# A change to a kernel

A Trainium2 kernel in raw Bass. Each change is traced through the code before it is run; then its result is given, and at the end why.

## The inputs

From the reference program:

~~~python
D_MODEL = 1024
BATCH = 1
SEQ = 1024
DEPTH = 1
GRID_W = 64
CTX_LEN = 256
HEAD_DIM = 64
W_SC = D_MODEL // 4
W_NA = D_MODEL // 2
NA_HEADS = W_NA // HEAD_DIM
W_CF = D_MODEL // 4
D_MIX = W_SC + W_NA + W_CF
SC_K = 3
CF_K = 31
NA_ROWS = 8
NA_COLS = 16
NORM_EPS = 1e-6
LN_EPS = 1e-5
PROJ_SIZES = [W_SC] * 4 + [W_NA] * 4 + [W_CF] * 3
PROJ_SPLITS = [int(s) for s in np.cumsum(PROJ_SIZES)[:-1]]
D_PROJ = int(sum(PROJ_SIZES))
_first_inputs = first_inputs
_narrow_inputs = first_inputs
A_HEADS = 4
A_HEAD_DIM = 64
A_WIDTH = A_HEADS * A_HEAD_DIM
IDX_HEADS = 4
IDX_DIM = 64
TOPK_MAX = 256
B_GROUPS = 4
B_WIDTH = 256
B_GROUP_DIM = B_WIDTH // B_GROUPS
CHUNK = 128
C_HEADS = 4
C_HEAD_DIM = 32
C_V_DIM = 2 * C_HEAD_DIM
C_WIDTH = C_HEADS * C_V_DIM
N_BRANCH = 3
D_FF = 4 * D_MODEL
Q_BLOCK = 128
EPS = 1e-6
NEG = -1e30
N_IN = sum(IN_SIZES)
_first_inputs_2 = second_inputs
_narrow_inputs_2 = second_inputs
BRANCH_WIDTH = 512
ATTN_HEADS = 8
ATTN_KV_HEADS = 2
WINDOW = 128
def setup_inputs(seed=0):
    out = dict(first_inputs(seed))
    for name, value in second_inputs(seed + 1).items():
        if name != "x":
            out[name + "_2"] = value
    for name, value in third_inputs(seed + 2).items():
        if name != "x":
            out[name + "_3"] = value
    return out
def setup_inputs(seed=0):
    import zlib
    import numpy as np
    out = dict(_drawn_inputs(seed))
    spreads = {}
    factors = {'ctx': 8.0, 'c_ctx': 8.0, 'diff_lambda_2': 26.744, 'attn_sinks_3': 6.074, 'ssd_D_3': 7.962}
    for name, (base, spread) in spreads.items():
        noise = np.random.default_rng([zlib.crc32(name.encode()), seed]).standard_normal(out[name].shape)
        drawn = base * np.exp(spread * noise) if base else spread * noise
        out[name] = __import__('jax').numpy.asarray(drawn.astype(out[name].dtype))
    for name, factor in factors.items():
        out[name] = (out[name] * factor).astype(out[name].dtype)
    return out
~~~

## The kernel

This version passes the check below. Parts that the changes do not touch are left out, as marked.

~~~python
from contextlib import ExitStack
from itertools import chain
import numpy as np
import concourse.bass as bass
from concourse import mybir
ALU = mybir.AluOpType
ACT = mybir.ActivationFunctionType
F32 = mybir.dt.float32
BF16 = mybir.dt.bfloat16
I32 = mybir.dt.int32
F32R = mybir.dt.float32r
AX = mybir.AxisListType.X
NEG = -1.0e30
D = 1024
S = 1024
NT = 8
KT = 8
class Lane:
    def __init__(self, e, sem, passed, chunks=None):
        self.e, self.sem, self.passed, self.chunks = e, sem, passed, chunks
        self.n, self.prev = 0, None
    def wait_ge(self, sem, value):
        if self.passed.get(sem.num, 0) < value:
            self.e.wait_ge(sem, value)
            self.passed[sem.num] = value
    def own(self):
        if self.prev is not None:
            self.wait_ge(*self.prev)
# ... lines 29 to 31 left out
    def step(self):
        self.n += 1
        self.prev = (self.sem, self.n)
        return self.sem, 1
    def give(self, sig):
        sig.n += 1
        self.prev = (sig.sem, sig.n)
        return sig.sem, 1
# ... lines 40 to 45 left out
        self.prev = u.free
# ... lines 47 to 53 left out
    def at(self, k):
        return self.sem, self.base + k
# ... lines 56 to 68 left out
        self.before, self.free = (bank.s_free, bank.uses - 1), (bank.s_free, bank.uses)
# ... lines 70 to 74 left out
        self.banks, self.at = list(banks), 0
# ... lines 76 to 78 left out
        self.at = (i + 1) % len(self.banks)
# ... lines 80 to 82 left out
        self.slot, self.buf, self.w, self.src, self.there, self.before = slot, buf, view, src, there, before
# ... lines 84 to 87 left out
        self.before = [b for i in slots for b in p.slast[i]]
        self.there = [p.expect(f"slot_{i}") for i in slots]
        use, free = p.closes + 2 * len(p.announced), max([b.closed for b in self.before])
        self.at = max(p.chunks[-1].at if p.chunks else 0, min(use, max(free + 1, use - 3)))
        p.nsplit += len(slots)
        self.count, self.done, self.closed = p.nsplit, None, None
# ... lines 94 to 104 left out
class Prog:
# ... lines 106 to 110 left out
        engines = {"T": nc.tensor, "V": nc.vector, "A": nc.scalar, "G": nc.gpsimd}
# ... lines 112 to 115 left out
        self.lanes = [{k: Lane(e, None if k == "T" else self.sem(f"{names[k]}_{strand}"), passed[k], chunks[k])
                       for k, e in engines.items()} for strand in ("first", "second", "third")]
# ... lines 118 to 122 left out
    def sig(self, name):
        old = self.signals.get(name)
        self.signals[name] = Signal(self.sem(name), old.n if old else 0)
        return self.signals[name]
# ... lines 127 to 131 left out
    def sb(self, ctx, shape, dt=F32):
        self.n += 1
        place = -(-self.nc.sbuf_base // 32) * 32
        buf = ctx.enter_context(self.nc.sbuf_tensor(f"t{self.n}", shape, dt))
        self.places[buf.name] = place
        return buf
    def rounded(self, buf, shape, skip=0, dt=F32R):
        self.n += 1
        return self.nc.alloc_sbuf_tensor_at(f"t{self.n}", shape, dt, offset=self.places[buf.name] + skip)
# ... lines 141 to 145 left out
    def weight(self, src, kt, cols):
# ... lines 147 to 243 left out
def mm(T, out, pairs, start=True, stop=True):
# ... lines 245 to 277 left out
def rest(n):
    for _ in range(n):
        yield
def pe_section_T(p, s, T, name, src, cols, ready, hT=None, kt=KT, w=None):
# ... lines 282 to 299 left out
def pe_section_N(p, s, T, name, src, cols, ready, kt=KT, w=None):
# ... lines 301 to 315 left out
def pe_split_T(p, s, T, name, src, cols, ready, h=None):
    h = h or p.h
    for c in range((cols + 127) // 128):
        n = min(128, cols - c * 128)
        w = p.chunk(src[:, c * 128:c * 128 + n], KT, n)
        for q in range(2):
            u = s.U[name, c, q] = p.g.next()
            T.wait_ge(*u.before)
            T.wait_ge(*p.s_wlow.at(w.count))
# ... lines 325 to 336 left out
def pe_split_N(p, s, T, name, src, cols, ready, h=None):
    h, w = h or p.h, p.chunk(src, KT, cols)
    for t in range(NT):
        u = s.U[name, t] = p.g.next()
        T.wait_ge(*u.before)
        T.wait_ge(*p.s_wlow.at(w.count))
# ... lines 343 to 367 left out
def pool_splits(p, G):
    for c in due(p, G):
        n = c.size()
        for q, i in enumerate(c.slots):
            G.wait_ge(*p.s_whigh.at(c.count - len(c.slots) + q + 1))
# ... lines 373 to 392 left out
def on_section_T(s, name, cols, empty):
    for c in range((cols + 127) // 128):
        for h in range(2):
            yield from rest(KT - 1)
            empty(c, h, s.U[name, c, h])
            yield
def on_section_N(s, name, empty):
    for t in range(NT):
        yield from rest(KT // 2 - 1)
# ... lines 402 to 407 left out
class Norm:
    def __init__(self, p, name, n, x, ready, junk, bufs, dest, g=None, last_g=None, loaded=(), wait=(), pair=False,
# ... lines 410 to 412 left out
        self.g, self.last_g, self.loaded, self.wait, self.pair = g, last_g, loaded, wait, pair
        self.after = after
        self.steps = 5 if last_g is not None else 3
        self.U, self.K = {}, {}
        of = "context" if after is not None else "norm"
        self.s_sq2, self.s_root2, self.s_scaled = [p.sig(f"{of}_{x}") for x in ("squares", "root", "scaled")]
        if last_g is not None:
            self.s_sq1, self.s_root1, self.s_x = p.sig("last_squares"), p.sig("last_root"), p.sig("last_scaled")
        if pair:
            self.s_high = p.sig("norm_high")
# ... lines 423 to 439 left out
def dve_norm(N, t, k, p, V):
    v, x = V.e, N.x[:, t, :]
    if N.last_g is not None and k == 1:
# ... lines 443 to 445 left out
    if k == N.steps - 2:
# ... lines 447 to 451 left out
        elif N.after is not None:
            V.wait_ge(*N.after.U[N.after.n - 2 + t, 1].full)
        if N.g is None:
# ... lines 455 to 466 left out
def act_norm(N, t, k, p, A):
    a, x = A.e, N.x[:, t, :]
    if N.last_g is not None and k == 0:
# ... lines 470 to 472 left out
        a.activation(N.junk, x, ACT.Square, accum_out=p.sm[:, t:t + 1]).then_inc(*A.give(N.s_sq1))
    if k == N.steps - 3:
        if N.last_g is not None:
# ... lines 476 to 480 left out
        a.activation(N.junk, x, ACT.Square, accum_out=p.sm[:, 8 + t:9 + t]).then_inc(*A.give(N.s_sq2))
# ... lines 482 to 488 left out
def pool_norm(N, t, k, p, G):
    if N.last_g is not None and k == 0:
# ... lines 491 to 501 left out
class Branches:
    def __init__(self, p, order, kt, cols, gate_src, weight_src, outs):
# ... lines 504 to 506 left out
        self.s_high, self.s_rest, self.s_parts = p.sig("branch_high"), p.sig("first_branch_rest"), p.sig("branch_parts")
# ... lines 508 to 513 left out
    def sum(self, p, m, bufs):
# ... lines 515 to 517 left out
        self.s_gate, self.s_sum = p.sig("gate"), p.sig("branch_added")
# ... lines 519 to 523 left out
    def sum_split(self, p, mlow, mhigh):
        self.mlow, self.mhigh = mlow, mhigh
        self.s_mhigh, self.s_mparts = p.sig("sum_high"), p.sig("sum_parts")
# ... lines 527 to 538 left out
def rest_of_gates(gates):
    yield from rest(len(gates) * 2 * KT)
# ... lines 541 to 555 left out
def pool_gates(p, G, gates):
    for g in gates:
        for h in range(2):
            yield from rest(KT - 1)
# ... lines 560 to 567 left out
def pe_products(p, B, T):
    def rows(i, w, ks):
        ch, br, h, c = B.pieces[i]
        n, hs, u = B.order.index(br), slice(h * 512, h * 512 + 512), B.U[i]
# ... lines 572 to 576 left out
    for i, (ch, br, h, c) in enumerate(B.pieces):
        if (h, c) == (0, 0):
            w = p.chunk(B.weight_src(br, ch), B.kt, B.cols)
        if i == 0:
            T.wait_ge(*p.s_wlow.at(w.count))
# ... lines 582 to 585 left out
        elif i >= 4:
            B.U[i] = p.g.next()
            T.wait_ge(*B.U[i].before)
            T.wait_ge(*p.s_wlow.at(w.count))
# ... lines 590 to 595 left out
def dve_products(p, B, V, split_sum):
# ... lines 597 to 602 left out
    def sum_left(i):
        if split_sum and i in B.whole:
            V.wait_ge(*B.s_mhigh.at(B.whole.index(i) + 1))
# ... lines 606 to 649 left out
def sp_products(p, B, SP, beside):
    n, per = len(B.bufs), 2 * B.cols // 128
    for i, (ch, br, h, c) in enumerate(B.pieces):
        j = (B.order.index(br) * 8 + ch * (B.cols // 128) + c) * 2 + h
# ... lines 654 to 668 left out
    off, at = {}, 0
# ... lines 670 to 675 left out
    at, m = p.off[name]
# ... lines 677 to 679 left out
def block1(p):
    with ExitStack() as c1:
        s = Stage()
        s.qT, s.kT = [p.sb(c1, [128, 4, S]) for _ in range(2)]
        s.vv, s.gg = [p.sb(c1, [128, NT, 512]) for _ in range(2)]
        s.aT, s.cT = [p.sb(c1, [128, 2, S]) for _ in range(2)]
# ... lines 686 to 703 left out
def modulate(p, s, c2):
# ... lines 705 to 710 left out
    s.s_silu, s.s_csb, s.s_ab = p.sig("silu_c"), p.sig("c_over_columns"), p.sig("scale_and_shift")
# ... lines 712 to 720 left out
def pe_modulate(p, s, T):
    T.wait_ge(*p.t_const)
    cs2 = s.cs[:, :].rearrange("p (w k) -> p k w", w=2)
    for i in range(8):
        s.N.round(i, pe_norm, p, T)
        w = p.weight(p.a["w_ada"][0, :, i * 256:i * 256 + 256], KT, 256)
# ... lines 727 to 745 left out
def dve_modulate(p, s, V):
# ... lines 747 to 750 left out
    v.tensor_copy(s.csb[:, :, :], s.cs[:, 0:8].unsqueeze(2).broadcast_to([128, 8, 128])).then_inc(*V.give(s.s_csb))
# ... lines 752 to 762 left out
    bv = vec(p, "b_ada")[:, 0:16].unsqueeze(2).broadcast_to([128, 16, 2])
# ... lines 764 to 777 left out
def act_modulate(p, s, A):
# ... lines 779 to 793 left out
    for w, x in ((0, p.hT), (1, s.hcT)):
        for k in range(1, KT, 2):
            a.activation(x[:, k, :], x[:, k, :], ACT.Identity, scale=s.ab[:, 2 * w, k:k + 1],
                         bias=s.ab[:, 2 * w + 1, k:k + 1]).then_inc(*A.step())
# ... lines 798 to 817 left out
def pe_project1(p, s, T):
# ... lines 819 to 821 left out
    for ch in range(2):
        w = p.weight(win[:, 1536 + ch * 256:1792 + ch * 256], KT, 256)
# ... lines 824 to 830 left out
    for ch in range(2):
        w = p.weight(win[:, 2048 + ch * 256:2304 + ch * 256], KT, 256)
# ... lines 833 to 864 left out
def act_project1(p, s, A):
    a = A.e
    for ch in range(2):
        for c in range(2):
            u = s.U[f"q{ch}", c, 0]
            A.wait_ge(*u.full)
            a.activation(half(s.qT, ch * 2 + c, 0), u.x[:, :], ACT.Copy, scale=0.125).then_inc(*A.free(u))
# ... lines 872 to 900 left out
def mix1(p, s, c2):
# ... lines 902 to 908 left out
    s.s_max, s.s_osb = p.sig("row_max"), p.sig("attention_out")
    s.s_conv, s.s_free = p.sig("short_conv_done"), p.sig("gate_used")
    s.s_taps, s.s_act, s.s_cf = p.sig("taps_done"), p.sig("conformer_squares"), p.sig("conformer_silu")
# ... lines 912 to 934 left out
def pe_attention1(p, s, T):
# ... lines 936 to 939 left out
    for n in range(64):
# ... lines 941 to 943 left out
        P, PT = s.pb[n % 2], s.pt[n % 2]
# ... lines 945 to 947 left out
        turn(p, T, ua, [P[:, b * 128:b * 128 + 128] for b in range(4)]).then_inc(*T.fill(ua))
        ub = s.U["turn_b", n] = p.g.next()
        T.wait_ge(*ub.before)
        ins = turn(p, T, ub, [P[:, nw + b * 128:nw + b * 128 + 128] for b in range(2)])
        if nw > 512:
            ins = T.e.transpose(ub.x[0:64, 256:384], P[:, 512:576], p.ident[:, :])
# ... lines 954 to 959 left out
        cols = slice(h * 64, h * 64 + 64)
# ... lines 961 to 978 left out
def dve_scores1(p, s, V, n):
# ... lines 980 to 987 left out
    bias = s.tb[:, h, slot:slot + nw // 64, :].rearrange("p s c -> p (s c)")
    v.tensor_tensor(x[:, 0:nw], x[:, 0:nw], bias, ALU.add).then_inc(*V.step())
# ... lines 990 to 1032 left out
def act_scores1(p, s, A, n):
# ... lines 1034 to 1040 left out
    A.e.activation(s.pb[n % 2][:, 0:nw + 256], u.x[:, 0:nw + 256], ACT.Exp, bias=s.mx[:, n % 16:n % 16 + 1],
                   accum_out=s.sums[:, n % 16:n % 16 + 1]).then_inc(*A.free(u))
# ... lines 1043 to 1071 left out
def pe_gates1(p, s, T):
    for ch in range(4):
        w = p.weight(p.a["w_ada"][0, :, 2 * D + ch * 256:2 * D + ch * 256 + 256], KT, 256)
# ... lines 1075 to 1084 left out
def pe_branches1(p, s, T):
# ... lines 1086 to 1095 left out
    yield from both(rest(60), gates(), 1.0)
# ... lines 1097 to 1107 left out
def dve_branches1(p, s, V):
# ... lines 1109 to 1111 left out
    for ch in range(4):
        yield from rest(KT // 2 - 1)
# ... lines 1114 to 1125 left out
    for c in range(2):
        v.tensor_scalar(aT[:, c, :], u_[:, c, :], w[:, 1, c:c + 1], None, ALU.mult).then_inc(*V.step())
        V.own()
        v.scalar_tensor_tensor(aT[:, c, 1:S], u_[:, c, 0:S - 1], w[:, 0, c:c + 1], aT[:, c, 1:S],
                               ALU.mult, ALU.add).then_inc(*V.step())
        V.own()
        v.scalar_tensor_tensor(aT[:, c, 0:S - 1], u_[:, c, 1:S], w[:, 2, c:c + 1], aT[:, c, 0:S - 1],
# ... lines 1133 to 1144 left out
    def taps():
        V.own()
        for c in range(2):
# ... lines 1148 to 1150 left out
            for k in range(31):
# ... lines 1152 to 1154 left out
                lo, hi = max(0, -sh), min(S, S - sh)
# ... lines 1156 to 1187 left out
def act_branches1(p, s, A):
    a, u_ = A.e, s.t1024
    yield from rest(4 * (KT // 2))
# ... lines 1191 to 1210 left out
    yield from both(rest(60), gates(), 1.0)
    for h in range(2):
# ... lines 1213 to 1219 left out
        for c in range(2):
            x = half(s.cT, c, h)
            a.activation(x, x, ACT.Silu, scale=vec(p, "ln_cf_g")[:, c:c + 1],
                         bias=vec(p, "ln_cf_b")[:, c:c + 1]).then_inc(*(A.give(s.s_cf) if c else A.step()))
        yield
    yield from on_section_T(s, "cg", 256, gate(ACT.Silu, lambda c, h: [s.K["cg", 0, h]] if c else []))
class AddOut:
    def __init__(self, p, operands, wh, src, begin, t_x, gate=None):
        self.src, self.begin, self.t_x, self.gate = src, begin, t_x, gate
        self.operands = [(m, p.rounded(m, m.shape), hi) for m, hi in operands]
        self.pairs = [(hi[:, k, :], lo[:, k, :]) for m, lo, hi in self.operands for k in range(m.shape[1])]
        self.ahead = [p.weight(src[:, ch * 256:ch * 256 + 256], KT, 256) for ch in range(4)]
        self.lows = [p.rounded(w.buf, [128, KT, 256]) for w in self.ahead]
        self.highs = [*wh, wh[0], p.rounded(self.ahead[0].buf, [128, KT, 256])]
        self.U, self.K = {}, {}
        self.s_whigh, self.s_w = p.sig("out_weight_high"), p.sig("out_weight_parts")
        self.s_thigh, self.s_tile = p.sig("out_tile_high"), p.sig("out_tile_parts")
PASSES = ((0,), (1,), (2, 3))
def pe_add_out(p, o, T, after):
    T.all_of(o.begin)
    for chs in PASSES:
        for t in range(NT):
            ts = slice(t * 128, t * 128 + 128)
# ... lines 1243 to 1256 left out
def dve_add_out(p, o, V, after):
    v = V.e
    def weight(ch):
# ... lines 1260 to 1262 left out
    def tile(t):
        ts = slice(t * 128, t * 128 + 128)
# ... lines 1265 to 1269 left out
    weight(0)
# ... lines 1271 to 1273 left out
    for chs in PASSES:
        for t in range(NT):
            for ch in chs:
                if ch == 0:
                    if t + 2 < NT:
                        tile(t + 2)
                    if t == 3:
                        weight(1)
                elif ch == 1 and t < 2:
                    weight(2 + t)
# ... lines 1284 to 1286 left out
                if o.gate is None:
# ... lines 1288 to 1300 left out
def act_add_out(p, o, A, after):
    a = A.e
    def weight(ch):
# ... lines 1304 to 1307 left out
    def tile(t):
        ts = slice(t * 128, t * 128 + 128)
# ... lines 1310 to 1313 left out
    weight(0)
    tile(0)
    tile(1)
    for t in range(2, NT):
        tile(t)
        if t == 5:
            weight(1)
    weight(2)
    weight(3)
    for t in range(NT):
        after(t)
def out1(p, s, c2):
# ... lines 1326 to 1331 left out
    high = [p.rounded(s.gg, [128, 2, S]), p.rounded(s.vv, [128, 4, S]), p.rounded(s.gg, [128, 2, S], 8 * S)]
    o = AddOut(p, list(zip((s.aT, s.qT, s.cT), high)), (w0, p.rounded(p.hT, [128, KT, 256])), p.a["w_out"][0],
               s.begin, t_x, (s.gate, s.tmp))
    t_spill = [p.expect(f"x{t}") for t in range(NT)]
    p.h = (tiled(p.rounded(p.hT, [128, KT, S])), p.rounded(p.xt, [128, NT, KT, 128]).rearrange("p t k c -> p k t c"))
# ... lines 1337 to 1369 left out
BATCHES = ((2, 3, 4), (5, 6, 7))
# ... lines 1371 to 1386 left out
def block2(p, th):
# ... lines 1388 to 1391 left out
    with ExitStack() as c1:
        s.aqT, s.iqT, s.cqT, s.ckT, s.ybT = [p.sb(c1, [128, 2, S]) for _ in range(5)]
# ... lines 1394 to 1400 left out
    p.hh, p.hl = p.rounded(p.hT, [128, KT, S]), p.sb(p.ctx, [128, KT, S], F32R)
    return mlp(p, mT, s.begin)
def mix2(p, s, c2):
# ... lines 1404 to 1406 left out
    s.kiT = p.sb(c2, [128, S])
    s.rb = [p.sb(c2, [128, 512]) for _ in range(2)]
    select_buffers(p, s, c2)
    s.P1 = [p.sb(c2, [128, S]) for _ in range(2)]
    P2 = p.sb(c2, [128, 2, S])
# ... lines 1412 to 1430 left out
    B.parts(*([[y[:, k, :] for k in range(2)] for y in ys] for ys in (
        (s.aqT, s.ybT, s.cqT), [p.rounded(y, [128, 2, S]) for y in (s.aqT, s.ybT, s.cqT)],
        [p.rounded(y, [128, 2, S]) for y in (s.iqT, P2, s.ckT)])))
    s.s_ws, s.s_lam = p.sig("sgu_weights_masked"), p.sig("lambda_exp")
    s.s_kroot, s.s_knormed = p.sig("key_roots"), p.sig("keys_normed")
    s.s_p, s.s_sq, s.s_out = p.sig("difference"), p.sig("root_of_squares"), p.sig("attention_out")
    s.s_vroot, s.s_vnormed, s.s_sgu = p.sig("gate_roots"), p.sig("gate_normed"), p.sig("gated_units")
    one, two, three_ = p.lanes
    pe_mix2(p, s, one["T"], two["T"], three_["T"])
    for br in (1, 2):
        p.announce(B.weight_src(br, 0), 2, 512)
    dve_mix2(p, s, one["V"], two["V"], three_["V"])
    act_mix2(p, s, one["A"], two["A"], three_["A"])
    pool_mix2(p, s, one["G"], two["G"], three_["G"])
    sp_mix2(p, s, p.sp)
def finish_branches2(p, s):
    B, one = s.B, p.lanes[0]
    p.g = Ring([*p.pg, p.po])
    B.sum(p, p.xt, [b[:, :] for b in s.gs + s.rb])
# ... lines 1450 to 1454 left out
def pe_turn_weights(p, s, T, key, P, nblk):
    s.parts[key] = []
    for g in range(0, nblk, 4):
# ... lines 1458 to 1460 left out
        turn(p, T, u, [P[:, (g + b) * 128:(g + b) * 128 + 128] for b in range(m)]).then_inc(*T.fill(u))
# ... lines 1462 to 1470 left out
def pe_times_values(p, s, T, key, po, out, values, last):
    g, n = 0, len(s.parts[key])
    for j, (i, m, u) in enumerate(s.parts[key]):
        T.wait_ge(*u.free)
        PT = s.pt[i % len(s.pt)]
# ... lines 1476 to 1486 left out
    th, win, flags = s.th, s.win, set()
# ... lines 1488 to 1504 left out
def selected(flags, n):
    if n % 4 == 0 and n >= 8:
        yield from until(flags, ("index", n // 4))
def picking(batch, flags):
    yield from rest(2 + 31 * len(batch))
    for i in batch:
        yield from rest(2)
        flags.add(("index", i))
        yield
def index_units(batch):
    return [(i, k0, min(512, (i + 1) * 128 - k0), h) for i in batch for k0 in range(0, (i + 1) * 128, 512)
            for h in range(4)]
def pe_index2(p, s, T, flags):
    T.wait_ge(*s.U["iq", 1, 1].free)
    T.wait_ge(*s.U["kt", 1].free)
    for batch in BATCHES:
        for i, k0, m, h in index_units(batch):
            hp = 64 * (h % 2)
            u = s.U["index", i, k0, h] = p.g.next()
            T.wait_ge(*u.before)
            mm(T, u.x[:, 0:m], [(s.iqT[hp:hp + 64, h // 2, i * 128:i * 128 + 128], s.kiT[hp:hp + 64, k0:k0 + m])]
               ).then_inc(*T.fill(u))
            yield
        yield from picking(batch, flags)
# ... lines 1529 to 1569 left out
def pe_filler2(p, s, T, flags):
    th, win = s.th, s.win
    yield from pe_split_N(p, s, T, "sv", win[:, 1348:1604], 256, th)
    yield from both(rest(NT), pe_split_N(p, s, T, "su", win[:, 1092:1348], 256, th), 4.0)
# ... lines 1574 to 1656 left out
        v.tensor_copy(s.kn[:, t, 64:128], s.kn[:, t, 0:64]).then_inc(*V.give(s.s_knormed))
    for name, dst in (("cq", s.cqT), ("ck", s.ckT)):
        for c in range(2):
            u = s.U[name, c, 0]
            V.wait_ge(*u.full)
            if name == "cq":
                v.tensor_scalar(half(dst, c, 0), u.x[:, :], 32.0 ** -0.5, None, ALU.mult).then_inc(*V.free(u))
            else:
                v.tensor_copy(half(dst, c, 0), u.x[:, :]).then_inc(*V.free(u))
    for t in range(0, NT, 2):
        u = s.U["cv", t]
        V.wait_ge(*u.full)
        v.tensor_copy(s.cv[:, t, :], u.x[:, 0:256]).then_inc(*V.free(u))
    flags = set()
    attention = chain(dve_diff2(p, s, Vd), until(flags, "av"), dve_attend2(p, s, Vd, flags))
    beside = chain(dve_filler2(p, s, Vf, flags), rest_of_gates(range(24)))
    run(both(dve_index2(p, s, V, flags), both(attention, beside, R2), R1))
def select_buffers(p, s, c2):
    q = s.q = Stage()
    s.sc = {i: p.sb(c2, [128, (i + 1) * 128]) for i in range(2, NT)}
# ... lines 1677 to 1688 stand in the diff
def pool_select_consts(s, G):
    q = s.q
    for b in range(31):
        G.e.memset(q.bits[:, b:b + 1], 1 << b).then_inc(*G.step())
    for i in range(2, NT):
        G.e.memset(q.least[:, i - 2:i - 1], float((i + 1) * 128 - TOP + 1)).then_inc(*G.step())
        G.e.memset(q.span[:, i - 2:i - 1], float(2 * TOP - 1 - (i + 1) * 128)).then_inc(
            *(G.step() if i < NT - 1 else G.give(q.s_consts)))
def dve_index2(p, s, V, flags):
    v = V.e
    V.wait_ge(*s.U["kt", 1].full)
    n = 0
    for x, batch in enumerate(BATCHES):
        for i, k0, m, h in index_units(batch):
            sc, r, wt = s.sc[i][:, k0:k0 + m], s.rb[n % 2][:, 0:m], s.iw[:, i, h:h + 1]
            V.wait_ge(*s.U["index", i, k0, h].free)
            V.own()
            if h == 0:
                v.tensor_scalar(sc, r, wt, None, ALU.mult).then_inc(*V.step())
            else:
                v.scalar_tensor_tensor(sc, r, wt, sc, ALU.mult, ALU.add).then_inc(*V.step())
            s.K["score", n] = V.prev
            n += 1
            if h == 3 and k0 + m == (i + 1) * 128:
                dg = s.sc[i][:, k0 + m - 128:k0 + m]
                V.own()
                v.tensor_tensor(dg, dg, p.tri[:, :], ALU.add).then_inc(*V.step())
            yield
        yield from dve_threshold(s, V, x)
        yield from dve_picked(s, V, x, flags)
def dve_count(s, V, x, i, than, op):
    q = s.q
    k = len(q.written)
    if k >= 2:
        V.wait_ge(*q.written[k - 2])
    V.e.tensor_scalar(q.unread[x][k % 2][:, 0:(i + 1) * 128], s.sc[i][:, :], than, 0.0, op, ALU.add,
                      accum_out=q.count[:, i - 2:i - 1]).then_inc(*V.step())
    q.written.append(V.prev)
def dve_threshold(s, V, x):
    v, q, batch, g = V.e, s.q, BATCHES[x], slice(3 * x, 3 * x + 3)
    V.wait_ge(*q.s_consts.at(1))
    V.own()
    for i in batch:
        dve_count(s, V, x, i, 0.0, ALU.is_ge)
    v.memset(q.P[:, g], 0.0).then_inc(*V.step())
    V.own()
    v.tensor_scalar(q.T[:, g], q.count[:, g], float(TOP), None, ALU.is_ge).then_inc(*V.step())
    V.own()
    v.tensor_scalar(q.sign[:, g], q.T[:, g], 2.0, -1.0, ALU.mult, ALU.add).then_inc(*V.step())
    signed = V.prev
    v.tensor_tensor(q.span[:, g], q.span[:, g], q.T[:, g], ALU.mult).then_inc(*V.step())
    V.own()
    v.tensor_tensor(q.least[:, g], q.least[:, g], q.span[:, g], ALU.add).then_inc(*V.step())
    yield
# ... lines 1743 to 1769 stand in the diff
        c, nk, sc = i - 2, (i + 1) * 128, s.sc[i][:, :]
        T, need, (tie, rank) = q.T[:, c:c + 1], q.need[:, c:c + 1], [b[:, 0:nk] for b in q.ties[x]]
        V.own()
        v.tensor_scalar(sc, sc, q.sign[:, c:c + 1], None, ALU.mult).then_inc(*V.step())
        V.own()
        dve_count(s, V, x, i, T, ALU.is_gt)
        counted = V.prev
        v.tensor_scalar(tie, sc, T, None, ALU.is_equal).then_inc(*V.step())
        tied = V.prev
        yield
        V.wait_ge(*counted)
        v.tensor_scalar(need, q.count[:, c:c + 1], -1.0, float(TOP), ALU.mult, ALU.add).then_inc(*V.step())
        V.wait_ge(*tied)
        v.tensor_tensor_scan(rank, tie, tie, 0.0, ALU.add, ALU.max).then_inc(*V.step())
        yield
        V.own()
        v.scalar_tensor_tensor(tie, rank, need, tie, ALU.is_gt, ALU.mult).then_inc(*V.step())
        V.own()
        v.scalar_tensor_tensor(s.notsel[i][:, :], sc, T, tie, ALU.is_lt, ALU.add).then_inc(*V.step())
        flags.add(("index", i))
# ... lines 1790 to 1914 left out
def act_mix2(p, s, A, Ad, Af):
# ... lines 1916 to 1921 left out
    for c in range(2):
        for h in range(2):
            u = s.U["iq", c, h]
            A.wait_ge(*u.full)
            a.activation(half(s.iqT, c, h), u.x[:, :], ACT.Copy, scale=0.125).then_inc(*A.free(u))
            closed(p, A, act_splits)
    for g in range(2):
        u = s.U["kt", g]
        A.wait_ge(*u.full)
        a.activation(s.kiT[:, g * 512:g * 512 + 512], u.x[:, :], ACT.Identity, scale=vec(p, "idx_g")[:, 0:1],
                     bias=vec(p, "idx_b")[:, 0:1]).then_inc(*A.free(u))
    for name, dst in (("cq", s.cqT), ("ck", s.ckT)):
        for c in range(2):
# ... lines 1935 to 1937 left out
            a.activation(half(dst, c, 1), u.x[:, :], ACT.Copy, scale=32.0 ** -0.5 if name == "cq" else 1.0
# ... lines 1939 to 1941 left out
        u = s.U["cv", t]
        A.wait_ge(*u.full)
        a.activation(s.cv[:, t, :], u.x[:, 0:256], ACT.Copy).then_inc(*A.free(u))
        if t % 4 == 3:
            closed(p, A, act_splits)
    flags = set()
    attention = chain(act_diff2(p, s, Ad), until(flags, "av"), act_attend2(p, s, Ad, flags))
    beside = chain(act_filler2(p, s, Af, flags), act_gates(p, s.B, Af, range(24)))
    run(both(act_index2(p, s, A, flags), both(attention, beside, R2), R1))
    for br in (1, 2):
        run(act_high_parts(s.B, A, br, range(2)))
def act_index2(p, s, A, flags):
    n = 0
    for batch in BATCHES:
        for i, k0, m, h in index_units(batch):
            u = s.U["index", i, k0, h]
            A.wait_ge(*u.full)
            if n >= 2:
                A.wait_ge(*s.K["score", n - 2])
# ... lines 1961 to 1967 stand in the diff
        u = s.U["diff", n, c]
        m = s.mx[:, (n % 2) * 4 + c:(n % 2) * 4 + c + 1]
        A.wait_ge(*s.K["diff_max", n, c])
        if n >= 2:
            A.wait_ge(*(s.K["diff_p", n - 2] if c else s.p1_done[n - 2]))
        A.e.activation((s.P2 if c else s.P1)[n % 2][:, 0:nk], u.x[:, 0:nk], ACT.Exp, bias=m,
                       accum_out=(s.s2 if c else s.s1)[:, n % 8:n % 8 + 1]).then_inc(*A.free(u))
def act_diff2(p, s, A):
    act_diff_scores(p, s, A, 0)
    yield
    for n in range(4 * NT):
        i, h = n // 4, n % 4
        yield
        act_turned(s, A, ("diff", n))
        yield
        if n + 1 < 4 * NT:
            act_diff_scores(p, s, A, n + 1)
            yield
        yield
# ... lines 1987 to 1996 left out
def act_filler2(p, s, A, flags):
# ... lines 1998 to 2004 left out
    yield from both(rest(NT), on_split_N(p, s, "su", A, gelu(s.u), act_splits), 4.0)
# ... lines 2006 to 2010 left out
    def copy(dst, scale):
        def empty(c, h, u):
            A.wait_ge(*u.full)
            a.activation(half(dst, c, h), u.x[:, :], ACT.Copy, scale=scale).then_inc(*A.free(u))
# ... lines 2015 to 2022 left out
def act_attend_scores(p, s, A, n):
# ... lines 2024 to 2026 left out
    A.e.activation(s.P1[n % 2][:, 0:nk], u.x[:, 0:nk], ACT.Exp, bias=s.amx[:, n % 8:n % 8 + 1],
                   accum_out=s.asum[:, n % 8:n % 8 + 1]).then_inc(*A.free(u))
# ... lines 2029 to 2048 left out
def pool_mix2(p, s, G, Gd, Gf):
    G.all_of(s.begin)
    G.all_of(s.t_c)
    G.e.affine_select(out=s.wsT[:, :, :], in_=s.wsT[:, :, :], compare_op=ALU.is_ge, fill=0.0, base=0,
# ... lines 2053 to 2060 left out
    flags = set()
    def index():
        for batch in BATCHES:
            yield from rest(len(index_units(batch)))
            yield from picking(batch, flags)
# ... lines 2066 to 2078 left out
    run(both(index(), both(attention, beside, R2), R1))
# ... lines 2080 to 2098 left out
def pool_filler2(p, s, G, flags):
# ... lines 2100 to 2110 left out
    yield from rest(NT)
# ... lines 2112 to 2126 left out
def mlp(p, mT, begin):
    with ExitStack() as c1:
        s = Stage()
        s.begin, s.mT = begin, mT
        s.hh, s.hl = p.sb(c1, [128, 8, S], F32R), p.hl
        one = p.lanes[0]
        with ExitStack() as c2:
            g, junk, b0, b1 = [p.sb(c2, [128, D]) for _ in range(4)]
            hi, w0 = [p.sb(c2, [128, KT, n], F32R) for n in (S, 256)]
            t_g, t_x = p.expect("z0"), [p.expect(f"x{t}") for t in range(NT)]
            o = AddOut(p, [(mT, hi)], (w0, p.rounded(s.hh, [128, KT, 256])), p.a["w_out_2"][0], begin, t_x)
# ... lines 2138 to 2156 left out
        s.ah, s.al = [p.sb(c1, [128, 4, S], F32R) for _ in range(2)]
# ... lines 2158 to 2161 left out
        for f in range(8):
            s.chunks += [(p.weight(p.a["w_ff1_2"][0, :, f * 512 + c * 256:f * 512 + c * 256 + 256], 8, 256), 8)
                         for c in range(2)]
            s.chunks += [(p.weight(p.a["w_ff2_2"][0, f * 512:f * 512 + 512, c * 512:c * 512 + 512], 4, 512), 4)
                         for c in range(2)]
        s.t_g = [p.expect("z0"), p.expect("z1")]
        s.rows = [p.rounded(s.hh, [128, 8, S], 0, F32)[:, q, :] for q in range(5)]
        s.t_spill = [p.expect("z2") for _ in range(NT)]
        s.used = {}
        s.s_high, s.s_split, s.s_act = p.sig("mlp_weight_high"), p.sig("mlp_weight_parts"), p.sig("mlp_act_parts")
# ... lines 2172 to 2187 left out
def pe_mlp(p, s, T):
    T.all_of(s.begin)
    for f in range(8):
        for c in range(4):
# ... lines 2192 to 2194 left out
            for h in range(2):
                hs = slice(h * 512, h * 512 + 512)
# ... lines 2197 to 2203 left out
        for cs in ((0, 1, 2, 3),) if f == 7 else ((0,), (1,), (2,), (3,)):
            for t in range(NT):
                ts = slice(t * 128, t * 128 + 128)
# ... lines 2207 to 2221 left out
    s.N.finish(pe_norm, p, T, beside=lambda t: pe_early(p, s.N, t, T))
# ... lines 2223 to 2226 left out
def pe_early(p, N, t, T):
    e = p.early
    T.wait_ge(*e.u.before)
    T.wait_ge(*p.s_wlow.at(e.w.count))
# ... lines 2231 to 2342 left out
        self.place, self.at = place, 0
# ... lines 2344 to 2352 left out
def block3(p, out, th):
    with ExitStack() as c1:
# ... lines 2355 to 2359 left out
        s.yA, s.yC, s.gs = take(4, S), take(4, S), [take(512) for _ in range(4)]
        s.room, s.rest = room, room[:, take.at:22784]
# ... lines 2362 to 2367 left out
        one, two = p.lanes[0], p.lanes[1]
# ... lines 2369 to 2375 left out
        run(both(pe_window(p, s.w, s, one["T"]), pe_gates(p, B, two["T"], GATES[0], th), Q1))
# ... lines 2377 to 2379 left out
        run(both(act_window(p, s.w, s, one["A"]), act_gates(p, B, two["A"], GATES[0]), Q1))
        run(both(pool_window(p, s.w, s, one["G"]), pool_gates(p, two["G"], GATES[0]), Q1))
# ... lines 2382 to 2390 left out
        run(both(pe_ssd(p, s.d, s, one["T"]), pe_gates(p, B, two["T"], GATES[1], th), Q2))
# ... lines 2392 to 2394 left out
        run(both(act_ssd(p, s.d, s, one["A"]), act_gates(p, B, two["A"], GATES[1]), Q2))
        run(both(pool_ssd(p, s.d, s, one["G"]), pool_gates(p, two["G"], GATES[1]), Q2))
# ... lines 2397 to 2399 left out
        ke = p.rounded(p.xt, [128, 2, S], 6144 * 4)
        B.parts([[y[:, k, :] for k in range(4)] for y in (s.yA, s.g.yT, s.yC)],
                [[p.rounded(s.room, [128, 4, S], q * 4)[:, k, :] for k in range(4)] for q in (0, 10240, 4096)],
# ... lines 2403 to 2411 left out
        run(both(pe_gla(p, s.g, s, one["T"]), pe_gates(p, B, two["T"], GATES[2], th), Q3))
# ... lines 2413 to 2415 left out
        run(both(act_gla(p, s.g, s, one["A"]), gates_and_parts(p, B, two["A"]), Q3))
        run(both(pool_gla(p, s.g, s, one["G"]), chain(pool_gates(p, two["G"], GATES[2][:4]),
                                                          pool_first_rest(B, two["G"], range(2)),
                                                          pool_gates(p, two["G"], GATES[2][4:]),
                                                          pool_first_rest(B, two["G"], range(2, 4))), Q3))
# ... lines 2421 to 2426 left out
def finish_branches(p, s):
    B, one = s.B, p.lanes[0]
    s.mT = s.rest[:, 4096:12288].rearrange("p (k s) -> p k s", s=S)
    B.sum(p, s.mT, s.gs)
    B.sum_split(p, p.rounded(s.room, [128, KT, S], (10240 + 4096) * 4), p.rounded(p.xt, [128, KT, S]))
    s.x = [p.rounded(p.hl, [128, KT, S], 0, F32)[:, 4 + t, :] for t in range(4)] + [p.hT[:, t, :] for t in range(4)]
# ... lines 2433 to 2460 left out
def pe_out3(p, B, o, T, ch):
    w = p.chunk(p.a["w_out_3"][0][:, ch * 256:ch * 256 + 256], KT, 256)
    def rows(t, ks):
        ts = slice(t * 128, t * 128 + 128)
# ... lines 2465 to 2468 left out
    T.wait_ge(*p.s_wlow.at(w.count))
# ... lines 2470 to 2535 left out
def pe_window(p, w, s, T):
# ... lines 2537 to 2541 left out
    for n in range(2 * NT):
# ... lines 2543 to 2549 left out
        P = w.pb[n % 2]
        T.wait_ge(*w.U["band", n].free)
        for b0 in range(0, 4 * nb, 4):
            u = p.g.next()
            T.wait_ge(*u.before)
            turn(p, T, u, [P[:, (b0 + b) * 128:(b0 + b) * 128 + 128] for b in range(4)]).then_inc(*T.fill(u))
# ... lines 2556 to 2633 left out
def dve_window_prepare(p, w, s, V):
# ... lines 2635 to 2666 left out
    for g in range(3 * NT):
        yield from rest(KT // 2 - 1)
# ... lines 2669 to 2673 left out
def dve_window(p, w, s, V):
# ... lines 2675 to 2678 left out
    for n in range(2 * NT):
# ... lines 2680 to 2690 left out
        yield from rest(len(w.parts[n]))
# ... lines 2692 to 2730 left out
def act_window_prepare(p, w, s, A):
# ... lines 2732 to 2763 left out
    for g in range(3 * NT):
        yield from rest(KT // 2 - 1)
# ... lines 2766 to 2774 left out
def act_window(p, w, s, A):
# ... lines 2776 to 2781 left out
    for n in range(2 * NT):
# ... lines 2783 to 2790 left out
        yield from rest(len(w.parts[n]))
# ... lines 2792 to 2802 left out
def act_band(w, A, n):
    a, t = A.e, n // 2
    nk, u, P = (256 if t else 128), w.U["band", n], w.pb[n % 2]
# ... lines 2806 to 2810 left out
    for e4 in range(4):
        a.activation(P[:, e4 * nk:e4 * nk + nk], s3[:, SLOT[e4], :], ACT.Exp, bias=m[:, e4:e4 + 1],
                     accum_out=sums[:, e4:e4 + 1]).then_inc(*(A.free(u) if e4 == 3 else A.step()))
    a.activation(e, e, ACT.Exp).then_inc(*A.give(w.s_sink))
def pool_window_prepare(p, w, s, G):
# ... lines 2816 to 2820 left out
    for g in range(3 * NT):
        yield from rest(KT // 2 - 1)
# ... lines 2823 to 2830 left out
def pool_masks(w, G):
# ... lines 2832 to 2834 left out
    g.affine_select(out=w.msk[:, :], in_=w.msk[:, :], compare_op=ALU.is_ge, fill=NEG, base=-1,
                    pattern=[[1, 256]], channel_multiplier=-1).then_inc(*G.step())
    G.own()
    g.affine_select(out=w.msk[:, :], in_=w.msk[:, :], compare_op=ALU.is_ge, fill=NEG, base=128,
                    pattern=[[-1, 256]], channel_multiplier=1).then_inc(*G.give(w.s_msk))
def pool_window(p, w, s, G):
    pool_splits(p, G)
    yield
    for n in range(2 * NT):
        yield from rest(2 * len(w.parts[n]) + (n + 2 < 2 * NT))
# ... lines 2845 to 2857 left out
def window_setup(p, s):
    take = Places(s.rest)
    w = s.w = Stage()
    w.kT, w.av = take(2, S), take(NT, 128)
    w.cc, w.sn, w.cck, w.snk3 = [take(NT, 64) for _ in range(4)]
    w.pb = [take(S) for _ in range(2)]
# ... lines 2864 to 2870 left out
    w.s_msk, w.s_abs, w.s_sin, w.s_root = p.sig("band_mask"), p.sig("angle_abs"), p.sig("angle_sin"), p.sig("rope_root")
    w.s_rot, w.s_sink, w.s_osb = p.sig("rotated"), p.sig("sink_exp"), p.sig("attention_out")
    w.parts, w.pt_done, w.pb_done = {}, [], []
def ssd_setup(p, s):
    take = Places(s.rest)
# ... lines 2876 to 2879 left out
    d.raw = [take(S) for _ in range(2)]
# ... lines 2881 to 2885 left out
    d.acs = take(S)[0:8, :]
# ... lines 2887 to 2897 left out
    d.s_msk, d.s_zero, d.s_conv, d.s_exp, d.s_ln, d.s_col = (p.sig("chunk_mask"), p.sig("state_zero"), p.sig("conv_silu"),
                                                           p.sig("dt_exp"), p.sig("dt_ln"), p.sig("a_exp"))
    d.s_ea, d.s_acs, d.s_dec, d.s_een, d.s_decay, d.s_xd, d.s_cb = (
        p.sig("decay_exp"), p.sig("dt_scan"), p.sig("chunk_decay"), p.sig("end_decay"), p.sig("decays"),
        p.sig("x_decayed"), p.sig("scores_decayed"))
    d.s_state, d.s_skip, d.s_gated, d.s_root, d.s_y = (p.sig("state"), p.sig("skip"), p.sig("gated"), p.sig("ssd_root"),
                                                      p.sig("ssd_out"))
# ... lines 2905 to 2931 left out
def pe_ssd(p, d, s, T):
# ... lines 2933 to 2936 left out
    def front(t):
        tl = slice(t * 128, t * 128 + 128)
        u = d.U["decay", t] = p.s.next()
        T.wait_ge(*u.before)
        for h in range(8):
            ins = mm(T, u.x[:, h * 128:h * 128 + 128],
                     [(p.ident[0:8, h:h + 1].broadcast_to([8, 128]), d.acs[:, tl])])
# ... lines 2944 to 3006 left out
def dve_ssd_prepare(p, d, s, V):
# ... lines 3008 to 3016 left out
    def conv(tile):
# ... lines 3018 to 3023 left out
        for k in range(3):
            sh = 3 - k
            V.own()
            v.scalar_tensor_tensor(y[:, sh:S], r[:, 0:S - sh], w[:, k, tile:tile + 1], y[:, sh:S],
                                   ALU.mult, ALU.add).then_inc(*V.step())
        d.K["conv", tile] = V.prev
    for tile in range(8):
        for h in range(2):
            yield from rest(KT - 1)
# ... lines 3033 to 3046 left out
    v.memset(d.seg[:, 0:S:64], 0.0).then_inc(*V.step())
# ... lines 3048 to 3146 left out
def act_ssd_prepare(p, d, s, A):
# ... lines 3148 to 3155 left out
    for tile in range(8):
        yield from rest(KT - 1)
        closed(p, A, act_splits)
        yield
        yield from rest(KT - 1)
# ... lines 3161 to 3171 left out
    def dt(c, h, u):
        hs = slice(h * 512, h * 512 + 512)
        A.wait_ge(*u.full)
        a.activation(d.x[:, hs], u.x[0:8, :], ACT.Identity, bias=d.col[:, 0:1]).then_inc(*A.free(u))
# ... lines 3176 to 3181 left out
    a.activation(d.l, d.l, ACT.Exp, scale=-1.0).then_inc(*A.give(d.s_exp))
# ... lines 3183 to 3195 left out
def act_ssd(p, d, s, A):
# ... lines 3197 to 3199 left out
    def front(t):
# ... lines 3201 to 3211 left out
        for h in range(8):
            a.activation(dcy[:, h, :], s3[:, h, :], ACT.Exp, bias=nak[:, h:h + 1]
# ... lines 3214 to 3221 left out
    for t in range(NT):
# ... lines 3223 to 3233 left out
        for g in range(2):
            x = slice(g * 256, g * 256 + 256)
            a.activation(d.tm[:, x], d.ys[t % 2][:, x], ACT.Square, accum_out=d.rms[:, g:g + 1]).then_inc(*A.step())
# ... lines 3237 to 3300 left out
    g.at = [take(4, 128) for _ in range(2)]
# ... lines 3302 to 3388 left out
def act_gla_prepare(p, g, s, A):
# ... lines 3390 to 3413 left out
    for cc in range(2):
        for h in range(2):
            u = g.U["up", cc, h]
            A.wait_ge(*u.full)
            a.activation(half(g.bcm, cc, h), u.x[:, :], ACT.Identity, bias=bg[:, cc:cc + 1]).then_inc(*A.free(u))
# ... lines 3419 to 3425 left out
    a.activation(g.ki, g.ki, ACT.Exp, scale=-1.0).then_inc(*A.give(g.s_exp))
# ... lines 3427 to 3432 left out
    a.activation(g.ke, g.ke, ACT.Exp, scale=1.0 / 16).then_inc(*A.step())
    a.activation(g.ki, g.bcm, ACT.Exp, scale=-1.0 / 16).then_inc(*A.step())
    gates(1, range(4, NT))
    a.activation(g.qd, g.bcm, ACT.Exp, scale=1.0 / 16).then_inc(*A.step())
    a.activation(g.dec, g.b4[:, :, :, 63], ACT.Exp, scale=1.0 / 16).then_inc(*A.give(g.s_decay))
# ... lines 3438 to 3446 left out
def pool_gla_prepare(p, q, s, G):
# ... lines 3448 to 3452 left out
    g.memset(q.seg[:, 0:S:64], 0.0).then_inc(*G.give(q.s_seg))
# ... lines 3454 to 3624 left out
~~~

## The check

Each version is built for the chip and then run in the instruction-level simulator with its race detector on. The run must end, and the outputs must be finite and agree with the reference within bounds. A version can fail by a data race, a semaphore race, a deadlock, NaN or inf, wrong values, a read of memory that it has not written, or a refusal by the build. The simulator fills memory that was never written with NaN and refuses most reads of bytes that still belong to an earlier tile.

## Change 1, to the kernel above

~~~diff
--- before.py
+++ after.py
@@ -1677,12 +1677,14 @@
     s.notsel = {i: p.rounded(s.sc[i - 1], [128, (i + 1) * 128], 0, BF16) for i in range(3, NT)}
     s.notsel[2] = p.sb(c2, [128, 3 * 128], BF16)
     q.unread = [[p.rounded(s.sc[7], [128, S], skip, BF16) for skip in (0, 2048)],
-                [p.rounded(b, [128, S], 0, BF16) for b in s.rb]]
+                [p.rounded(s.kiT, [128, S], 0, BF16), p.rounded(s.iqT, [128, S], 0, BF16)]]
+    q.unread_signs = [p.rounded(b, [128, S], 0, BF16) for b in s.rb]
+    q.s_trial, q.s_signs = p.sig("threshold_bit_set"), p.sig("signs_summed")
     q.ties = [(s.sc[6][:, :], s.sc[5][:, :]), (s.kiT[:, :], s.iqT[:, 0, :])]
     q.written = []
     small = p.sb(c2, [128, 60])
     q.least, q.span, q.count, q.sign, q.T, q.need = [small[:, a:a + 6] for a in range(0, 36, 6)]
-    q.P, q.trial = small[:, 36:42], small[:, 42:48]
+    q.P, q.trial, q.most = small[:, 36:42], small[:, 42:48], small[:, 48:51]
     ints = p.sb(c2, [128, 48], I32)
     q.taken, q.bits = ints[:, 0:6], ints[:, 16:48]
     q.s_consts = p.sig("selection_bits")
@@ -1743,27 +1745,73 @@
     V.wait_ge(*signed)
     for i in batch:
         v.tensor_scalar(s.sc[i][:, :], s.sc[i][:, :], q.sign[:, i - 2:i - 1], None, ALU.mult).then_inc(*V.step())
+    if x:
+        for i, weight in ((5, 1.0), (6, 2.0), (7, 2.0)):
+            v.tensor_scalar(q.most[:, i - 5:i - 4], q.least[:, i - 2:i - 1], -weight, (i + 1) * 128 + weight - 1.0,
+                            ALU.mult, ALU.add).then_inc(*V.step())
     dve_trial(q, V, g, 30)
     yield
-    for b in range(30, -1, -1):
-        V.own()
-        for i in batch:
+    if x == 0:
+        for b in range(30, -1, -1):
+            V.own()
+            for i in batch:
+                dve_count(s, V, x, i, q.trial[:, i - 2:i - 1], ALU.is_ge)
+                if i < batch[-1]:
+                    yield
+            V.own()
+            v.tensor_tensor(q.taken[:, g], q.count[:, g], q.least[:, g], ALU.is_ge).then_inc(*V.step())
+            dve_taken(q, V, g, b)
+            yield
+    else:
+        for b in range(30, -1, -1):
+            V.own()
+            dve_count(s, V, x, 5, q.trial[:, 3:4], ALU.is_lt)
+            yield
+            yield
+            V.own()
+            V.wait_ge(*q.s_signs.at(2 * (31 - b)))
+            v.tensor_tensor(q.taken[:, g], q.count[:, g], q.most, ALU.is_le).then_inc(*V.step())
+            dve_taken(q, V, g, b)
+            yield
+        two = slice(4, 6)
+        v.scalar_tensor_tensor(q.trial[:, two], q.P[:, two], 0.75 * 2.0 ** -23, q.P[:, two], ALU.mult, ALU.add
+                               ).then_inc(*V.step())
+        V.own()
+        for i in (6, 7):
             dve_count(s, V, x, i, q.trial[:, i - 2:i - 1], ALU.is_ge)
-            if i < batch[-1]:
-                yield
-        V.own()
-        v.tensor_tensor(q.taken[:, g], q.count[:, g], q.least[:, g], ALU.is_ge).then_inc(*V.step())
-        V.own()
-        v.copy_predicated(q.P[:, g], q.taken[:, g], q.trial[:, g]).then_inc(*V.step())
-        V.own()
-        if b:
-            dve_trial(q, V, g, b - 1)
-        else:
-            v.tensor_tensor(q.T[:, g], q.P[:, g], q.sign[:, g], ALU.mult).then_inc(*V.step())
+        V.own()
+        v.tensor_tensor(q.taken[:, two], q.count[:, two], q.least[:, two], ALU.is_ge).then_inc(*V.step())
+        V.own()
+        v.copy_predicated(q.P[:, two], q.taken[:, two], q.trial[:, two]).then_inc(*V.step())
+        V.own()
+    v.tensor_tensor(q.T[:, g], q.P[:, g], q.sign[:, g], ALU.mult).then_inc(*V.step())
+def dve_taken(q, V, g, b):
+    V.own()
+    V.e.copy_predicated(q.P[:, g], q.taken[:, g], q.trial[:, g]).then_inc(*V.step())
+    V.own()
+    if b:
+        dve_trial(q, V, g, b - 1)
+def act_signs(s, A, flags):
+    q, n = s.q, 0
+    yield from rest(2)
+    for b in range(31):
+        A.wait_ge(*q.s_trial.at(31 + b + 1))
+        for i in (7, 6):
+            if n >= 2:
+                A.wait_ge(*q.s_signs.at(n - 1))
+            A.e.activation(q.unread_signs[n % 2][:, 0:(i + 1) * 128], s.sc[i][:, :], ACT.Sign,
+                           bias=q.trial[:, i - 2:i - 1], scale=-1.0, accum_out=q.count[:, i - 2:i - 1]
+                           ).then_inc(*A.give(q.s_signs))
+            n += 1
+            yield
+        yield
+    for i in BATCHES[1]:
+        yield from rest(2)
+        flags.add(("index", i))
         yield
 def dve_trial(q, V, g, b):
     V.e.tensor_tensor(q.trial[:, g].bitcast(I32), q.P[:, g].bitcast(I32),
-                      q.bits[:, b:b + 1].broadcast_to([128, 3]), ALU.bitwise_or).then_inc(*V.step())
+                      q.bits[:, b:b + 1].broadcast_to([128, 3]), ALU.bitwise_or).then_inc(*V.give(q.s_trial))
 def dve_picked(s, V, x, flags):
     v, q = V.e, s.q
     for i in BATCHES[x]:
@@ -1961,7 +2009,7 @@
             A.e.activation(s.rb[n % 2][:, 0:m], u.x[:, 0:m], ACT.Relu).then_inc(*A.free(u))
             n += 1
             yield
-        yield from picking(batch, flags)
+        yield from (act_signs(s, A, flags) if batch is BATCHES[1] else picking(batch, flags))
 def act_diff_scores(p, s, A, n):
     nk = (n // 4 + 1) * 128
     for c in range(2):
~~~

### Trace

1. The diff, hunk by hunk.
- `select_buffers`: batch 1 `q.unread` moves from the two `s.rb` to bf16 views of `s.kiT` and `s.iqT`. `q.unread_signs` takes the `s.rb`. New signals are `q.s_trial` and `q.s_signs`. `q.most` is `small[:, 48:51]`.
- `dve_threshold`: for `x == 1` three writes of `q.most`; the loop counts only i=5 on Vector; a final one-ulp step follows for i=6 and 7. The `q.T` write moves past the loop.
- `dve_taken` and `act_signs` are new. `dve_trial` now increments `q.s_trial`.
- `act_index2`: batch 1 runs `act_signs` in place of `picking`.

2. Do the semaphore counts match? `dve_trial` runs once before the loop and once for each b from 30 to 1, which is 31 times per batch. `act_signs` waits for `31 + b + 1`: 32 on its first trip, 47 at b=15, 62 at b=30. The 31 gives of batch 1 reach 32 to 62. Vector waits for `2 * (31 - b)`: 2 at b=30, 32 at b=15, 62 at b=0. ACT gives two per trip, so these agree.

3. Can the two in-order queues block each other? Counting slots from the threshold's start, Vector does the initial counts in slot 0, the trial in 1, the count in 2, nothing in 3, and the wait for both signs in 4. ACT rests in 0 and 1, then does i=7 in slot 2 and i=6 in slot 3. Each wait looks back to an earlier slot, every trip takes three slots on both, and the total of 2 + 93 + 9 matches `picking`. No cycle shows.

4. Is the arithmetic right? `Sign(trial - sc)` sums to L - G. With n columns and E ties the sum is 2L + E - n. `q.most` is n + 1 - 2*least, and for E of 0 or 1 the test reduces to L <= n - least. With more ties a true threshold v can be refused, and the search ends one ulp below v. The step `P*0.75*2^-23 + P` adds between 0.75 and 1.5 ulp before rounding, so it lands on the next float, where an `is_ge` count decides. For i=5 the limit is n - least against a count of `is_lt`, which is also right. Values close.

5. Are the buffers free when first used? PE read `kiT` and `iqT` for the index units. Vector waited on the last unit's `free`, which ACT gives after PE's fill, so those reads are over. ACT's writes into `rb` start after trial 32, which Vector issues after its last `rb` reads and after own-waits. `act_signs` waits `at(n - 1)` before reusing the buffer of n-2. In the other direction, Vector rewrites `q.trial` only after the signs wait and `V.own()`. `small` has 60 columns, so 48:51 fits.

6. ACT reads `sc[7]`, scaled by Vector just before the trial, and waits only on the trial. Is that ordered? The same shape stands in `pool_select_consts`, where many memsets precede one `give(q.s_consts)`, the one that `dve_threshold` waits for. On the passing code's pattern, a later completion on one elementwise queue covers earlier ones. This gives no fault to rest on.

7. The new `q.most` writes read `q.least`. The last write is `v.tensor_tensor(q.least..., ALU.add).then_inc(*V.step())`. Call the count of `signed` m; then span is m+1 and least is m+2. After that come `yield`, `V.wait_ge(*signed)` for m (already passed), three multiplications of `sc`, and the read of `q.least`. No wait for m+2 stands in this strand. The old code first read `q.least` in the loop, after `V.own()`. The Trainium skill's page on VectorE's perf modes says the DRAIN does not make a same-engine read-after-write safe, though it also reports that one intervening op removed the measured staleness. On the chip the three multiplications probably hide it; as a matter of ordering it is open. Another strand's wait on a later instruction at the `yield` might cover it, so this suspicion is likely but depends on interleaving.

8. `q.unread[1]` now shares bytes with `q.ties[1] = (s.kiT[:, :], s.iqT[:, 0, :])`. In `dve_picked`, `dve_count(... T, ALU.is_gt)` is followed directly by `v.tensor_scalar(tie, sc, T, None, ALU.is_equal)`, with no `own` and no `yield`. Which buffer does the count write? It is picked by k = `len(q.written)`, modulo 2.
- Batch 0: 3 initial + 93 + 3 picked = 99.
- Batch 1: initial k=99 to 101; the loop's 31 counts k=102 to 132; the step's two k=133 and 134.
- Picked: i=5 has k=135, i=6 has k=136, i=7 has k=137.

9. At i=5, k is odd, so the count writes `iqT`. `tie` writes `kiT`, last written at k=134 and awaited through `V.own()`. `rank` writes `iqT` after `V.wait_ge(*tied)` and `V.wait_ge(*counted)`. That trip closes; i=7 is the same.

10. At i=6, k is even. The count writes `kiT` in bf16 over columns 0:896, bytes 0 to 1791. `tie` then writes `kiT` in fp32 over 0:896, bytes 0 to 3583. `V.wait_ge(*counted)` comes only after the tie instruction. The two writes overlap and nothing orders them. Formerly the count went to `rb`, apart from `kiT`; in batch 0 it goes to `sc[7]`, apart from `sc[6]` and `sc[5]`.

11. Does such a write-after-write matter on one engine? `dve_count` itself waits on `q.written[k - 2]` before rewriting a scratch nobody reads, and `act_signs` does the same. That wait guards only a write after a write, so the kernel treats this pair as needing order. Step 6's completion order does not supply it: no wait stands between the two instructions.

12. Remaining places. The `q.T` write follows `V.own()` in `dve_taken` for b=0, or the last `V.own()` of the step. Batch 1's `sc` multiplications in `dve_picked` follow the wait for sign 62. The later readers of `rb` and `iqT` are partly left out, and nothing rests on them.

13. Weighing: semaphore counts, slots and values hold. Two unordered pairs remain on Vector. `q.most` against `q.least` is met first but may be covered by another strand. The count against `tie` in `kiT` at i=6 stands on every schedule. The forecast is a reported data race.

Verdict before the run: it fails with a data race (chance of passing: 8 in 100).

### Result

The version failed with a data race.

~~~text
RaceCondition: Single-core race (core 0)
READ(t84) without proper synchronization with prior op WRITE(t84) which is DVE instruction #1171, but this READ is only synchronized with DVE instructions through #1170.
Prior Instruction I-10512 : DVE TensorTensor wait:S[dve_first]>=475 out=[dt.float32@t84_set+3:[[60, 128], [1, 3]]] in=[dt.float32@t84_set+3:[[60, 128], [1, 3]], dt.float32@t84_set+9:[[60, 128], [1, 3]]] op=AluOpType.add  update:S[dve_first]++1
Current Instruction I-10516 : DVE TensorScalarPtr out=[dt.float32@t84_set+48:[[60, 128], [1, 1]]] in=[dt.float32@t84_set+3:[[60, 128], [1, 1]], -1, 768] op0=AluOpType.mult reverse0=False op1=AluOpType.add reverse1=False apply_transpose=False is_tensor_scalar_addr=False is_scalar_tensor_tensor=False is_tensor_tensor_scan=False negate_second_output=False  update:S[dve_first]++1
~~~

## Trying a fix

Step 7 found this: I-10512 adds into `q.least` (`t84` from column 3); I-10516 writes column 48 with -1 and 768, the i=5 `q.most`, synchronized only through #1170, not #1171. A `V.own()` must precede those reads. Step 10's `kiT` pair needs `counted` awaited before `tie`.

~~~diff
--- before.py
+++ after.py
@@ -1747,4 +1747,5 @@
         v.tensor_scalar(s.sc[i][:, :], s.sc[i][:, :], q.sign[:, i - 2:i - 1], None, ALU.mult).then_inc(*V.step())
     if x:
+        V.own()
         for i, weight in ((5, 1.0), (6, 2.0), (7, 2.0)):
             v.tensor_scalar(q.most[:, i - 5:i - 4], q.least[:, i - 2:i - 1], -weight, (i + 1) * 128 + weight - 1.0,
@@ -1823,4 +1824,5 @@
         dve_count(s, V, x, i, T, ALU.is_gt)
         counted = V.prev
+        V.wait_ge(*counted)
         v.tensor_scalar(tie, sc, T, None, ALU.is_equal).then_inc(*V.step())
         tied = V.prev
~~~

The added `V.own()` waits for the last `sc` multiplication, which is later than the add into `q.least`. The moved wait orders the bf16 count before the fp32 `tie` in `kiT`. Both waits are on earlier Vector work, so no count or slot changes and no cycle can arise. What remains is a fault hidden behind the first, likely in the exchange with ACT or in left-out readers of `rb` and `iqT`. Chance of passing: 80 in 100.

The patched version passed the check.

The pass confirms that the two waits suffice; the patched version was not run on a chip, and neither hunk was tested alone. "The moved wait" is an added one: the later `V.wait_ge(*counted)` stays. Both pairs get real order, a little more than needed: `q.most` now also waits for the `sc` multiplications, and `tie` waits at i=5 and 7 and in batch 0, where the scratch is separate. Saving `V.prev` after the `q.least` add would be narrower.

## Why change 1 failed

The rule is the message's: program order on Vector does not order a read after a write, so a wait or an explicit drain must cover the last writer. The earlier kernel had the same `wait_ge(*signed)`, but first read `q.least` inside the loop, after `V.own()`. The Trainium skill's VectorE page says the DRAIN does not make such a read safe, but that one intervening Vector op removed the measured staleness. Three stand here, so that measurement gives no sign of a stale read on a chip; the same page says that AWS's compiler still treats such a read as needing a semaphore, and this pair was not run on a chip.

The trace in hindsight. The forecast was right. Step 7 found the reported pair. Step 13 put it first too, yet rested certainty on the `kiT` overlap.

The result settles the doubt in step 7, "depends on interleaving", and in step 13, "may be covered by another strand": nothing covered it.

The second pair, steps 8 to 11, recounts correctly. Whether the checker reports it was not run, since both waits went in together. Step 6 rests on the earlier kernel's pattern, and the patched version does not test it: its added `V.own()` makes Vector wait for the `sc` multiplications before it issues the first trial on which ACT waits.

To carry over. When a change adds an earlier reader of a value, find the count of that value's last write and check that some wait ahead of the new read reaches that count or a later one; a saved wait such as `signed` may name an older instruction. When scratch moves onto a shared buffer, follow its alternation through each trip against the buffer's other writers and readers.
